# A change to a kernel

A Trainium2 kernel in Tile for eight cores. Each change is traced through the code before it is run; then its result is given, and at the end why.

## The inputs

From the reference program:

~~~python
D_MODEL = 1024
BATCH = 1
SEQ = 1024
DEPTH = 1
CHUNK = 64
N_META = 16
META_PAD = CHUNK - N_META
A_HEADS = 6
A_DK = 64
A_DV = 64
A_WIDTH = A_HEADS * A_DV
B_HEADS = 6
B_HEADDIM = 64
B_WIDTH = B_HEADS * B_HEADDIM
B_GROUPS = 2
B_DSTATE = 128
B_CONV = 4
B_CONV_DIM = B_WIDTH + 2 * B_GROUPS * B_DSTATE
C_GROUPS = 16
C_GROUP_CH = 16
C_WIDTH = C_GROUPS * C_GROUP_CH
C_STATE = 64
D_MIX = A_WIDTH + B_WIDTH + C_WIDTH
D_FF = 4 * D_MODEL
SPLITS = (A_WIDTH, A_WIDTH, A_WIDTH, A_WIDTH, B_WIDTH, B_CONV_DIM, B_HEADS, C_WIDTH)
D_IN = sum(SPLITS)
ALPHA = (2 * DEPTH) ** 0.25
BETA = (8 * DEPTH) ** -0.25
LN_EPS = 1e-5
RMS_EPS = 1e-6
S5_MAX_RE = -1e-4
kernel_name = 'hybrid_hgrn2_ssd_s5_deepnorm'
_first_inputs = setup_float32
_narrow_inputs = setup_float32
~~~

The reference program's inputs, by name, type and shape, before any split over the cores:

~~~text
x: bfloat16 [1, 1024, 1024]
meta_tokens: bfloat16 [16, 1024]
w_in: bfloat16 [1, 1024, 3078]
hgrn_lb_logits: bfloat16 [1, 384]
hgrn_norm_w: bfloat16 [1, 64]
m2_conv_w: bfloat16 [1, 4, 896]
m2_conv_b: bfloat16 [1, 896]
m2_dt_bias: bfloat16 [1, 6]
m2_a_log: bfloat16 [1, 6]
m2_d: bfloat16 [1, 6]
m2_norm_w: bfloat16 [1, 384]
s5_a_re: bfloat16 [1, 16, 64]
s5_a_im: bfloat16 [1, 16, 64]
s5_log_dt: bfloat16 [1, 16]
s5_b_re: bfloat16 [1, 16, 64, 16]
s5_b_im: bfloat16 [1, 16, 64, 16]
s5_c_re: bfloat16 [1, 16, 16, 64]
s5_c_im: bfloat16 [1, 16, 16, 64]
s5_d: bfloat16 [1, 256]
s5_glu_w: bfloat16 [1, 256, 256]
s5_glu_b: bfloat16 [1, 256]
w_out: bfloat16 [1, 1024, 1024]
ln1_g: bfloat16 [1, 1024]
ln1_b: bfloat16 [1, 1024]
w_mlp_in: bfloat16 [1, 1024, 4096]
w_mlp_out: bfloat16 [1, 4096, 1024]
ln2_g: bfloat16 [1, 1024]
ln2_b: bfloat16 [1, 1024]
~~~

## The kernel

This version passes the check below. Parts that the changes do not touch are left out, as marked.

~~~python
import math
import numpy as np
import ml_dtypes
import concourse.bass as bass
from concourse import mybir
AF = mybir.ActivationFunctionType
OP = mybir.AluOpType
AX = mybir.AxisListType
BF = mybir.dt.bfloat16
F32 = mybir.dt.float32
ALPHA = 2.0 ** 0.25
SH = ("core_a", "core_b", "hbm")
SYNC = lambda: mybir.DependencyInfo(mybir.DependencyClass.Sync, mybir.DependencyReason.DATA)
def input_shard_spec():
    return {
        "s5_a_re": (None, SH, None),
        "s5_a_im": (None, SH, None),
        "s5_log_dt": (None, SH),
        "s5_b_re": (None, SH, None, None),
        "s5_b_im": (None, SH, None, None),
        "s5_c_re": (None, SH, None, None),
        "s5_c_im": (None, SH, None, None),
        "s5_d": (None, SH),
    }
def _const_bf():
    a = np.zeros((128, 8, 128), np.float32)
    i = np.arange(128)
    s, t = i[:, None], i[None, :]
    for l in range(5):
        h = 1 << l
        a[:, l] = (s // (2 * h) == t // (2 * h)) & (s % (2 * h) < h) & (t % (2 * h) >= h)
    a[:, 5] = s == t
    a[:, 6] = s <= t
    a[:, 7] = s > t
    return a.reshape(128, 1024).astype(ml_dtypes.bfloat16)
def _rank_table():
    t = np.zeros((8, 17), np.float32)
    for r in range(8):
        t[r, 0] = r == 0
        t[r, 1:9] = np.arange(8) < r
        t[r, 9:17] = 1.0 - t[r, 1:9]
    return t
def _iota_row():
    row = np.concatenate([np.arange(9), 8.0 * np.arange(130)])
    p, c = np.arange(128)[:, None], np.arange(32)[None, :]
    return np.concatenate([np.tile(row, (128, 1)), p // 64 == c // 16], axis=1).astype(np.float32)
def kernel(tc, ins, outs):
    nc = tc.nc
    V, A, T, G, SP = nc.vector, nc.scalar, nc.tensor, nc.gpsimd, nc.sync
    GRP = [list(range(8))]
    id_d = nc.inline_tensor(np.eye(128).astype(ml_dtypes.bfloat16), name="id_d")
    cbf_d = nc.inline_tensor(_const_bf(), name="cbf_d")
    rk_d = nc.inline_tensor(_rank_table(), name="rk_d")
    io_d = nc.inline_tensor(_iota_row(), name="io_d")
    with tc.sbuf_pool(name="sb", bufs=1) as sb, tc.sbuf_pool(name="wr", bufs=9) as wr, \
            tc.psum_pool(name="ps", bufs=1) as pp:
        TAG = dict(agr="tA9", hid="tA9", dg="tB8", lnr="tB8", sw="tC9", lh="tC9", xp="t2a", u4="u4", hn="t2a", mt="t2b", h1T="t2b",
                   xo="t2c", fo="t2c", um="t2d", yT="t2d", s5m5="s5m1", s5m6="s5m2", s5m7="s5m3", s5m8="s5m4",
                   osq="tst", yb="gs", yy="hT", n2="hT", y2="xb", osq2="fP", gl="s5args", gl2="trig", zse="lt", ydz="c32", sc6="tA",
                   z1="s5m1", z2="s5m2", zy="s5m3", oa="sq_")
        def st(shape, dt, name):
            return sb.tile(shape, dt, name=name, tag=TAG.get(name, name))
        def pt(shape, dt, tag, bufs):
            return pp.tile(shape, dt, name="ps_" + tag, tag=tag, bufs=bufs)
        def small(shape, dt, name, src, eng=None):
            t = st(shape, dt, name)
            (eng or SP).dma_start(out=t[:], in_=src)
            return t
        win = ins["w_in"][0].rearrange("(k p) c -> p k c", p=128)
        last = []
        def wload(src, cols, nk, split, depth=2):
            t = wr.tile([128, nk, cols], BF, name="w", tag="w")
            step = nk // split
            for i in range(split):
                d = SP.dma_start(out=t[:, i * step:(i + 1) * step, :], in_=src[:, i * step:(i + 1) * step, :])
                if len(last) >= depth:
                    tc.add_manual_dep(d.ins, last[-depth].ins.name, SYNC(), reason="throttle")
                last.append(d)
                if spacing[0]:
                    next_small()
            return t
        wo_v = ins["w_out"][0].rearrange("(k p) c -> p k c", p=128)
        w1_v = ins["w_mlp_in"][0].rearrange("(k p) c -> p k c", p=128)
        w2_v = ins["w_mlp_out"][0].rearrange("(k p) c -> p k c", p=128)
        w_o, w1, w2 = [], [], []
        jobs = [(w_o, wo_v[:, 4 * i:4 * i + 4, :], 1024, 4) for i in range(2)]
        jobs += [(w1, w1_v[:, :, 512 * i:512 * i + 512], 512, 8) for i in range(8)]
        jobs += [(w2, w2_v[:, 4 * i:4 * i + 4, :], 1024, 4) for i in range(8)]
        gate_op = []
        def prefetch(n):
            for _ in range(n):
                if jobs:
                    if len(jobs) <= 16 and not gate_op:
                        held[0] += 1
                        continue
                    dst, src, cols, nk = jobs.pop(0)
                    n0 = len(last)
                    dst.append(wload(src, cols, nk, 4, 3))
                    if gate_op and len(gate_op) == 1:
                        for d in last[n0:n0 + 3]:
                            tc.add_manual_dep(d.ins, gate_op[0].name, SYNC(), reason="exchange first")
                        gate_op.append(None)
                    while held[0] and gate_op:
                        held[0] -= 1
                        prefetch(1)
        held = [0]
        def sp(dst, src):
            SP.dma_start(out=dst, in_=src)
        A.preload_act_table_set("natural_log_exp_and_others")
        pid = A.partition_id()
        xo = st([128, 1024], BF, "xo")
        xp = st([16, 1024], BF, "xp")
        rk = st([128, 17], F32, "rk")
        x2 = ins["x"][0]
        A.dma_start(out=xp[:], in_=x2[bass.ds(((pid * 128) + 1008) % 1024, 16), :])
        A.dma_start(out=xo[:], in_=x2[bass.ds(pid * 128, 128), :])
        A.dma_start(out=rk[:], in_=rk_d[bass.ds(pid, 1), :].partition_broadcast(128))
        ldt_b = st([128, 1], BF, "ldt_b")
        for g in range(2):
            G.dma_start(out=ldt_b[g * 64:(g + 1) * 64, :], in_=ins["s5_log_dt"][0:1, g:g + 1].partition_broadcast(64))
        are_b = small([128, 1], BF, "are_b", ins["s5_a_re"][0].rearrange("g (n o) -> (g n) o", o=1), G)
        aim_b = small([128, 1], BF, "aim_b", ins["s5_a_im"][0].rearrange("g (n o) -> (g n) o", o=1), G)
        iot = small([128, 171], F32, "iot", io_d[:, :], G)
        ident = st([128, 128], BF, "ident")[:]
        mt = st([16, 1024], BF, "mt")
        cw = st([35, 128], BF, "cw")
        b6 = st([128, 2, 6], BF, "b6")
        b16 = st([128, 2, 16], BF, "b16")
        c16 = st([32, 2, 64], BF, "c16")
        s5d = st([32, 1], BF, "s5d")
        d3 = st([128, 3], BF, "d3")
        cbf = st([128, 1024], BF, "cbf")
        nwa = st([128, 64], BF, "nwa")
        nwb = st([128, 384], BF, "nwb")
        gluw = st([32, 8, 256], BF, "gluw")
        glub = st([128, 256], BF, "glub")
        ln8 = st([16, 128], BF, "ln8")
        d3s = ins["m2_d"][0:1, :].rearrange("o (m e) -> o m e", e=2)
        smalls = [
            (mt[:], ins["meta_tokens"][:, :]),
            (cw[0:28, :], ins["m2_conv_w"][0].rearrange("j (m p) -> (j m) p", p=128)),
            (cw[28:35, :], ins["m2_conv_b"][0].rearrange("(m p) -> m p", p=128)),
            (b6[:, 0, :], ins["m2_dt_bias"][0:1, :].partition_broadcast(128)),
            (b6[:, 1, :], ins["m2_a_log"][0:1, :].partition_broadcast(128)),
            (cbf[:], cbf_d[:, :]),
            (b16[:, 0, :], ins["s5_b_re"][0].rearrange("g n c -> (g n) c")),
            (b16[:, 1, :], ins["s5_b_im"][0].rearrange("g n c -> (g n) c")),
            (c16[:, 0, :], ins["s5_c_re"][0].rearrange("g c n -> (g c) n")),
            (c16[:, 1, :], ins["s5_c_im"][0].rearrange("g c n -> (g c) n")),
            (s5d[:], ins["s5_d"][0].rearrange("(c o) -> c o", o=1)),
            (d3[0:64, :], d3s[:, :, 0].partition_broadcast(64)),
            (d3[64:128, :], d3s[:, :, 1].partition_broadcast(64)),
            (nwa[:], ins["hgrn_norm_w"][0:1, :].partition_broadcast(128)),
            (nwb[:], ins["m2_norm_w"][0:1, :].partition_broadcast(128)),
            (gluw[:], ins["s5_glu_w"][0].rearrange("(r c) o -> c r o", c=32)),
            (glub[:], ins["s5_glu_b"][0:1, :].partition_broadcast(128)),
            (ln8[0:8, :], ins["ln1_g"][0].rearrange("(k p) -> k p", p=128)),
            (ln8[8:16, :], ins["ln1_b"][0].rearrange("(k p) -> k p", p=128)),
        ]
        def next_small():
            if smalls:
                sp(*smalls.pop(0))
        spacing = [False]
        w_f = wload(win[:, :, 384:768], 384, 8, 2)
        sp(ident, id_d[:, :])
        next_small()
        next_small()
        spacing[0] = True
        w_q = wload(win[:, :, 0:384], 384, 8, 2)
        w_u = wload(win[:, :, 2816:3078], 262, 8, 2)
        w_x0 = wload(win[:, :, 1920:2368], 448, 8, 2)
        w_x1 = wload(win[:, :, 2368:2816], 448, 8, 2)
        w_i = wload(win[:, :, 768:1152], 384, 8, 2)
        w_g = wload(win[:, :, 1152:1536], 384, 8, 2)
        w_z = wload(win[:, :, 1536:1920], 384, 8, 2)
        prefetch(1)
        eps = st([128, 2], F32, "eps")
        c32 = st([128, 3, 128], F32, "c32")
        tri32, up32, one32 = c32[:, 0, :], c32[:, 1, :], c32[:, 2, :]
        trib = cbf[:, 768:896]
        flag = rk[:, 0:1]
        nflag = st([128, 1], F32, "nflag")
        um = st([32, 8, 144], BF, "um")
        ur = st([32, 8, 144], BF, "ur")
        yg = st([128, 8, 32], BF, "yg")
        yr = st([128, 8, 32], BF, "yr")
        agm = st([128, 594], BF, "agm")
        agr = st([128, 8, 594], BF, "agr")
        fr = [st([128, 8, 512], BF, f"fr{i}")[:] for i in range(2)]
        h64 = lambda ap: ap.rearrange("p (h c) -> p h c", c=64)
        b64 = lambda ap, p=128: ap.unsqueeze(2).to_broadcast([p, 6, 64])
        q3 = lambda t: t[:].rearrange("p (a b) -> p a b", a=3)
        with tc.collective(replica_groups=GRP, sems=5,
                           shared_outs=[ur[:], yr[:], agr[:], fr[0], fr[1]]) as cc:
            ET = mybir.EngineType
            order = tc.manual_schedule(engines={ET.PE, ET.DVE, ET.Activation, ET.Pool})
            order.__enter__()
            def weave(a, b):
                n, m, j = len(a), len(b), 0
                for i in range(n):
                    a[i]()
                    while j < m and j * n <= (i + 1) * m - n:
                        b[j]()
                        j += 1
                for i in range(j, m):
                    b[i]()
            Sx = st([128, 432], F32, "Sx")
            shi = st([128, 6, 128], BF, "shi")
            kt = st([128, 2, 8, 32], BF, "kt")
            zero = st([128, 384], BF, "zero")
            xb = st([128, 7, 147], BF, "xb")
            xd = st([128, 2, 6], F32, "xd")
            V.memset(eps[:, 0:1], 1e-6)
            V.memset(eps[:, 1:2], 1e-5)
            V.memset(c32[:, 2, :], 1.0)
            V.memset(xd[:], 0.0)
            V.memset(Sx[:], 1.0)
            V.memset(xb[:, :, 0:3], 0.0)
            V.memset(zero[:], 0.0)
            V.memset(shi[:], 0.0)
            V.memset(kt[:], 0.0)
            sc = st([128, 24], F32, "s5sc")
            A.activation(sc[:, 2:3], ldt_b[:], AF.Exp)
            hT = st([128, 8, 144], BF, "hT")
            pxo = [pt([128, 4, 128], BF, "a", 2) for _ in range(2)]
            for k in range(8):
                T.transpose(pxo[k // 4][:, k % 4, :], xo[:, k * 128:(k + 1) * 128], ident)
            pxp = pt([128, 2, 8, 16], BF, "b", 2)
            for k in range(8):
                T.transpose(pxp[:, 0, k, :], xp[:, k * 128:(k + 1) * 128], ident[0:16, 0:16])
                T.transpose(pxp[:, 1, k, :], mt[:, k * 128:(k + 1) * 128], ident[0:16, 0:16])
            A.copy(hT[:, 0:4, 16:144], pxo[0][:])
            V.tensor_copy(hT[:, 4:8, 16:144], pxo[1][:])
            V.tensor_scalar(nflag[:], flag, -1.0, 1.0, OP.mult, OP.add)
            tmpm = st([128, 8, 16], F32, "tmpm")
            V.tensor_scalar(tmpm[:], pxp[:, 1], flag, None, OP.mult)
            V.scalar_tensor_tensor(hT[:, :, 0:16], pxp[:, 0], nflag[:], tmpm[:], OP.mult, OP.add)
            pcw = pt([128, 35], BF, "b", 2)
            T.transpose(pcw[:], cw[:], ident[0:35, 0:35])
            cwT = st([128, 35], F32, "cwT")
            V.tensor_copy(cwT[:], pcw[:])
            A.preload_act_table_set("sigmoid_and_others")
            dg = st([128, 28, 128], BF, "dg")
            dorder = [j * 7 + m for m in range(7) for j in range(4)]
            dgop = lambda e, i: (lambda: e.tensor_scalar(dg[:, i, :], ident, cwT[:, i:i + 1], None, OP.mult))
            for i in dorder[16:28]:
                dgop(G, i)()
            MAGIC = 12582912.0
            C1 = 6.28125
            C2 = float(np.float32(2 * math.pi - 6.28125))
            C3 = 2 * math.pi - 6.28125 - C2
            PI = 3.1415925
            kk = st([128, 140], F32, "s5kk")
            trig = st([128, 2, 139], F32, "trig")
            mag = st([128, 9], F32, "mag")
            ea = st([128, 6], F32, "ea")
            args = st([128, 2, 139], F32, "s5args")
            def reduce_(x, k):
                return [lambda: V.tensor_scalar(k, x, 1.0 / (2 * math.pi), MAGIC, OP.mult, OP.add),
                        lambda: V.tensor_scalar(k, k, -MAGIC, None, OP.add),
                        lambda: V.scalar_tensor_tensor(x, k, -C1, x, OP.mult, OP.add),
                        lambda: V.scalar_tensor_tensor(x, k, -C2, x, OP.mult, OP.add),
                        lambda: V.scalar_tensor_tensor(x, k, -C3, x, OP.mult, OP.add)]
            s5a = [lambda: V.tensor_copy(sc[:, 0:1], are_b[:]),
                   lambda: V.tensor_copy(sc[:, 1:2], aim_b[:]),
                   lambda: V.tensor_scalar(sc[:, 0:1], sc[:, 0:1], -1e-4, None, OP.min),
                   lambda: V.tensor_tensor(sc[:, 4:5], sc[:, 1:2], sc[:, 2:3], OP.mult),
                   lambda: V.tensor_tensor(sc[:, 3:4], sc[:, 0:1], sc[:, 2:3], OP.mult)]
            s5a += reduce_(sc[:, 4:5], kk[:, 0:1])
            s5a += [lambda: V.tensor_scalar(args[:, 0, :], iot[:, 0:139], sc[:, 4:5], None, OP.mult)]
            s5a2 = reduce_(args[:, 0, :], kk[:, 0:139])
            s5a2 += [lambda: V.tensor_scalar(args[:, 0, :], args[:, 0, :], PI, -PI, OP.min, OP.max),
                     lambda: V.scalar_tensor_tensor(args[:, 1, :], args[:, 0, :], -1.0, args[:, 0, :], OP.mult, OP.min),
                     lambda: V.tensor_scalar(args[:, 1, :], args[:, 1, :], math.pi / 2, None, OP.add)]
            weave([dgop(V, i) for i in dorder[0:16]], s5a)
            def projT(w, c0, n):
                p = pt([128, n, 144], F32, "a", 2)
                for m in range(n):
                    for k in range(8):
                        T.matmul(p[:, m, :], w[:, k, c0 + m * 128:c0 + (m + 1) * 128], hT[:, k, :],
                                 start=(k == 0), stop=(k == 7))
                return p
            fP = st([128, 432], F32, "fP")
            kb = st([128, 432], BF, "kb")
            qv = st([128, 432], BF, "qv")
            sq_ = st([128, 432], F32, "sq_")
            flat = lambda p: p[:].rearrange("p a b -> p (a b)")
            pf = projT(w_f, 0, 3)
            A.activation(fP[:], flat(pf), AF.Sigmoid)
            A.activation(kb[:], flat(pf), AF.Sigmoid, scale=-1.0)
            pq = projT(w_q, 0, 3)
            A.activation(sq_[:], flat(pq), AF.Sigmoid)
            prefetch(2)
            A.preload_act_table_set("natural_log_exp_and_others")
            b632 = st([128, 2, 6], F32, "b632")
            V.tensor_copy(b632[:], b6[:])
            pdt = pt([128, 2, 6], F32, "b", 2)
            for k in range(8):
                T.matmul(pdt[:, 0, :], hT[:, k, 16:144], w_u[:, k, 0:6], start=(k == 0), stop=(k == 7))
            for k in range(8):
                T.matmul(pdt[0:16, 1, :], hT[:, k, 0:16], w_u[:, k, 0:6], start=(k == 0), stop=(k == 7))
            pu = pt([128, 2, 144], F32, "c", 2)
            for m in range(2):
                for k in range(8):
                    T.matmul(pu[:, m, :], w_u[:, k, 6 + m * 128:134 + m * 128], hT[:, k, :], start=(k == 0), stop=(k == 7))
            prefetch(1)
            G.tensor_copy(c32[:, 0:2, :], cbf[:, 768:1024].rearrange("p (a b) -> p a b", a=2))
            X = [st([128, 432], BF, f"X{l}") for l in range(7)]
            def view(t, l):
                h = 1 << l
                if l <= 3:
                    v = t[:].rearrange("p (n two h) -> p n two h", two=2, h=h)
                    return (lambda e: v[:, :, e, :]), (lambda e: v[:, :, e, h - 1:h].to_broadcast([128, 432 // (2 * h), h]))
                v = t[:].rearrange("p (a b) -> p a b", a=3)[:, :, 16:144].rearrange("p a (n two h) -> p a n two h", two=2, h=h)
                n = 128 // (2 * h)
                if n == 1:
                    return (lambda e: v[:, :, 0, e, :]), (lambda e: v[:, :, 0, e, h - 1:h].to_broadcast([128, 3, h]))
                return (lambda e: v[:, :, :, e, :]), (lambda e: v[:, :, :, e, h - 1:h].to_broadcast([128, 3, n, h]))
            def level(l):
                Pv, Pb = view(fP, l)
                Sv, _ = view(Sx, l)
                Xv, _ = view(X[l], l)
                qq, _ = view(qv, l)
                kk_, _ = view(kb, l)
                return [lambda: V.tensor_tensor(Xv(0), kk_(0), Sv(0), OP.mult),
                        lambda: V.tensor_tensor(Sv(0), Sv(0), Pb(1), OP.mult),
                        lambda: V.tensor_tensor(Xv(1), qq(1), Pv(1), OP.mult),
                        lambda: V.tensor_tensor(Pv(1), Pv(1), Pb(0), OP.mult)]
            xa = st([128, 2, 6], F32, "xa")
            xe = st([128, 2, 6], F32, "xe")
            dtt = st([128, 2, 6], F32, "dtt")
            dA = st([128, 2, 6], F32, "dA")
            tA = st([128, 6, 128], F32, "tA")
            lv0 = level(0)
            for op in lv0[:2]:
                op()
            V.tensor_tensor(xd[:, 0, :], pdt[:, 0, :], b632[:, 0, :], OP.add)
            V.tensor_tensor(xd[0:16, 1, :], pdt[0:16, 1, :], b632[0:16, 0, :], OP.add)
            V.scalar_tensor_tensor(xa[:], xd[:], -1.0, xd[:], OP.mult, OP.min)
            A.activation(xe[:], xa[:], AF.Exp)
            A.activation(xe[:], xe[:], AF.Ln, bias=1.0)
            A.activation(ea[:], b632[:, 1, :], AF.Exp)
            A.activation(mag[:], iot[:, 0:9], AF.Exp, scale=sc[:, 3:4])
            for m in range(2):
                for s4 in range(4):
                    A.copy(um[:, 4 * m + s4, :], pu[32 * s4:32 * s4 + 32, m, :])
            i0 = cc.remote_dma_broadcast_einops(ur[:], um[:], remote_sem=cc.sems[0], rearrange="R p S f -> S p R f")
            cc.wait_inc(cc.sems[0], i0, acquire=[ur[:]])
            V.tensor_tensor(qv[:], flat(pq), sq_[:], OP.mult)
            weave(lv0[2:] + level(1), s5a2)
            for op in level(2):
                op()
            V.scalar_tensor_tensor(dtt[:], xd[:], 0.0, xe[:], OP.max, OP.add)
            V.scalar_tensor_tensor(dA[:], dtt[:], -1.0, ea[:].unsqueeze(1).to_broadcast([128, 2, 6]), OP.mult, OP.mult)
            xc = st([128, 7, 144], BF, "xc")
            wcol = [(w_x0, 0), (w_x0, 128), (w_x0, 256), None, (w_x1, 64), (w_x1, 192), (w_x1, 320)]
            lt = st([128, 6, 128], BF, "lt")
            GR = ((0, 1, 2), (3, 4, 5), (6,))
            def xproj(grp):
                p = pt([128, 3, 144], F32, "a", 2)
                for i, m in enumerate(grp):
                    if m == 3:
                        for half, (w, c0) in enumerate(((w_x0, 384), (w_x1, 0))):
                            for k in range(8):
# ... lines 365 to 370 left out
                A.copy(xb[:, grp[0]:grp[0] + len(grp), 3:147], p[:, 0:len(grp), :])
            def conv(grp):
                pcv = pt([128, 3, 144], F32, "b", 2)
                for i, m in enumerate(grp):
                    for j in range(4):
                        T.matmul(pcv[:, i, :], dg[:, j * 7 + m, :], xb[:, m, j:j + 144], start=(j == 0), stop=(j == 3))
                for i, m in enumerate(grp):
                    A.activation(xc[:, m, :], pcv[:, i, :], AF.Silu, bias=cwT[:, 28 + m:29 + m])
            for h in range(6):
                G.tensor_scalar(tA[:, h, :], tri32, dA[:, 0, h:h + 1], None, OP.mult)
            xproj(GR[0])
            xproj(GR[1])
# ... lines 383 to 397 left out
            V.tensor_tensor(ecp[:], ecp[:], dtt[0:16, 1, :], OP.mult)
            V.tensor_scalar(ecp[:], ecp[:], flag[0:16, :], None, OP.mult)
            DD = st([128, 9], F32, "DD")
            V.tensor_copy(DD[:, 3:9], ecs[:, 2, :])
# ... lines 402 to 417 left out
            for m in range(3):
                G.tensor_scalar(dgd[:, m, :], ident, d33[:, m:m + 1], None, OP.mult)
            d32 = st([32, 1], F32, "d32")
            G.tensor_copy(d32[:], s5d[:])
            drep = st([32, 4, 32], BF, "drep")
            G.tensor_scalar(drep[:], ident[0:32, 0:32].unsqueeze(1).to_broadcast([32, 4, 32]), d32[:], None, OP.mult)
            crw = craw[:].rearrange("p i g n -> p i (g n)")
            c32t = st([128, 2, 32], F32, "c32t")
            nr, den, t0, t1, sre, sim = (sc[:, i:i + 1] for i in (5, 6, 7, 10, 8, 9))
            lre, lim, bim_ = sc[:, 0:1], sc[:, 1:2], pw[:, 1, 1:2]
            s5b = [lambda: V.tensor_tensor(t0, lre, lre, OP.mult),
# ... lines 429 to 431 left out
                   lambda: V.tensor_tensor(pw[:, 1], mag[:], trig[:, 0, 0:9], OP.mult),
                   lambda: V.tensor_scalar(nr, pw[:, 0, 1:2], -1.0, None, OP.add),
                   lambda: V.tensor_scalar(npw[:], pw[:], -1.0, None, OP.mult),
                   lambda: V.tensor_tensor(t0, nr, lre, OP.mult),
                   lambda: V.tensor_tensor(t1, nr, lim, OP.mult),
# ... lines 437 to 439 left out
                   lambda: V.tensor_tensor(sim, sim, den, OP.mult),
                   lambda: V.tensor_scalar(tb[:, 0], brm[:, 1], sim, None, OP.mult),
                   lambda: V.tensor_scalar(tb[:, 1], brm[:, 0], sim, None, OP.mult),
                   lambda: V.scalar_tensor_tensor(bb[:, 0], brm[:, 0], sre, tb[:, 0], OP.mult, OP.subtract),
                   lambda: V.scalar_tensor_tensor(bb[:, 1], brm[:, 1], sre, tb[:, 1], OP.mult, OP.add)]
# ... lines 445 to 511 left out
            for a in range(3):
                V.scalar_tensor_tensor(agm[:, a * 64:a * 64 + 64], spre[:, a * 64:a * 64 + 64], DD[:, a:a + 1], psa[0][:, a, :], OP.mult, OP.add)
            i2 = cc.remote_dma_broadcast_einops(agr[:], agm[:], remote_sem=cc.sems[2], repeat="R p f -> S p R f")
            cc.wait_inc(cc.sems[2], i2, acquire=[agr[:]])
            gs = st([128, 384], F32, "gs")
            gw = st([128, 384], F32, "gw")
            zs = st([128, 384], F32, "zs")
            def gate(w, t):
                p = pt([128, 384], F32, "a", 2)
                for k in range(8):
                    T.matmul(p[:], hT[:, k, 16:144], w[:, k, :], start=(k == 0), stop=(k == 7))
                A.activation(t[:], p[:], AF.Silu)
# ... lines 524 to 533 left out
            for b in range(4):
                src = ur[:].rearrange("p r (j t) -> p t r j", t=8)
                for hf in range(2):
                    A.copy(u4[32 * b:32 * b + 32, hf], src[:, 7 - 4 * hf - b])
            def bc(ap, n):
                return ap.unsqueeze(1).to_broadcast([128, n, 32])
            def bp(ap, n):
                return ap.unsqueeze(2).to_broadcast([128, n, 32])
            cp = st([128, 2, 9, 32], BF, "cp")
            bpw = st([128, 2, 8, 32], BF, "bpw")
# ... lines 544 to 578 left out
            for a in range(3):
                for e in range(2):
                    r = slice(e * 64, e * 64 + 64)
                    x5, x6 = q3(X[5])[r, a, 16:144], q3(X[6])[r, a, 16:144]
                    T.matmul(phi[e][0:32, a, 32:64], x5[:, 0:32], x5[:, 32:64], start=True, stop=True)
# ... lines 584 to 601 left out
            def gram(h):
                a, e = h // 2, h % 2
                r = slice(e * 64, e * 64 + 64)
                sm = sb.tile([128, 6, 128], BF, name="sm", tag="sm", bufs=3)
                pgs = []
                for j0 in (0, 3):
                    pg = pt([128, 3, 128], F32, "c" if h % 2 else "a", 2)
                    for j in range(3):
                        l = j0 + j
                        lh = q3(X[l])[r, a, 16:144] if l < 5 else q3(kb)[r, a, 16:144]
                        rh = q3(X[l])[r, a, 16:144] if l < 5 else q3(qv)[r, a, 16:144]
                        T.matmul(pg[:, j, :], lh, rh, start=True, stop=True)
                    pgs.append(pg)
                return sm, pgs
            def mask(sm, pgs, h, extra):
                m3 = lambda j0: cbf[:, j0 * 128:j0 * 128 + 384].rearrange("p (a b) -> p a b", a=3)
                g1 = sb.tile([128, 3, 128], BF, name="g1", tag="g1", bufs=2)
                A.copy(g1[:], pgs[1][:])
                ops = []
                if h % 2:
                    g0 = sb.tile([128, 3, 128], BF, name="g0", tag="g1", bufs=2)
                    A.copy(g0[:], pgs[0][:])
                    ops.append(lambda: V.tensor_tensor(sm[:, 3:6, :], g1[:], m3(3), OP.mult))
                    ops.append(lambda: V.tensor_tensor(sm[:, 0:3, :], g0[:], m3(0), OP.mult))
                else:
                    ops.append(lambda: V.tensor_tensor(sm[:, 0:3, :], pgs[0][:], m3(0), OP.mult))
                    ops.append(lambda: V.tensor_tensor(sm[:, 3:6, :], g1[:], m3(3), OP.mult))
                weave(ops, list(extra))
            def av(h, sm):
                a, e = h // 2, h % 2
                v_ = vm[:, h * 64:h * 64 + 64]
                for l in range(6):
                    T.matmul(po[e][:, a, :], sm[:, l, :], v_, start=False, stop=False)
            sms = {}
            def gm(h, extra=()):
                sm, pgs = gram(h)
                mask(sm, pgs, h, extra)
                sms[h] = sm
            gm(0)
# ... lines 641 to 691 left out
            for b in range(4):
                r = slice(32 * b, 32 * b + 32)
                A.copy(kt[r, 1, 3 - b:8, :], pk[r, 0:5 + b, :])
                A.copy(kt[r, 0, 7 - b:8, :], pk[r, 0:1 + b, :])
            gm(3, wops)
            av(2, sms[2])
            sw = st([128, 7, 576], BF, "sw")
            for R in (5, 0, 1, 6, 2, 3, 4):
                (G if R in (5, 6) else V).tensor_tensor(
                    sw[:, R, :].rearrange("p (h c) -> p h c", c=64),
                    agr[:, R, 0:576].rearrange("p (h c) -> p h c", c=64),
                    wq[:, R, :].unsqueeze(2).to_broadcast([128, 9, 64]), OP.mult)
            gm(4)
            av(3, sms[3])
            gm(5)
            av(4, sms[4])
            ydz = st([128, 384], F32, "ydz")
            V.tensor_tensor(ydz[:], pyd[:], zs[:], OP.mult)
            ygv = yg[:].rearrange("p s (h j) -> p h s j", h=2)
            py = pt([128, 2, 128], F32, "b", 2)
            for ho in range(2):
                terms = [(kt[:, 1, 4 * ho:4 * ho + 4, :], u4o[1])]
                if ho:
                    terms.append((kt[:, 0, 4:8, :], u4o[0]))
                terms += [(cp[:, i, 1 + 4 * ho:5 + 4 * ho, :], xst[:, i]) for i in range(2)]
                for n_, (lh, rh) in enumerate(terms):
                    T.matmul(py[:, ho, :], lh.rearrange("p t c -> p (t c)"), rh, start=(n_ == 0), stop=(n_ == len(terms) - 1))
            A.activation(ygv, py[:].rearrange("p h (s j) -> p h s j", s=8), AF.Gelu_apprx_tanh)
            i1 = cc.remote_dma_broadcast_einops(yr[:], yg[:], remote_sem=cc.sems[1], rearrange="R p S f -> S p R f")
            cc.wait_inc(cc.sems[1], i1, acquire=[yr[:]])
            av(5, sms[5])
            pyo = [pt([128, 192], F32, t, 2) for t in ("b", "c")]
            RS = [7, 0, 1, 5, 2, 3, 4, 6]
            def comb(R):
                for h in range(6):
                    a, r = h // 2, slice((h % 2) * 64, (h % 2) * 64 + 64)
                    rhs = sw[r, R, a * 64:a * 64 + 64] if R < 7 else spre[r, a * 64:a * 64 + 64]
                    T.matmul(po[h % 2][:, a, :], qt[r, a, 16:144], rhs, start=False, stop=(R == 6 and a == 2))
                for g in range(2):
                    rhs = sw[:, R, 192 + 192 * g:384 + 192 * g] if R < 7 else spre[:, 192 + 192 * g:384 + 192 * g]
                    T.matmul(pyo[g][:], xc[:, 5 + g, 16:144], rhs, start=(R == 7), stop=(R == 6))
            for R in RS[:4]:
                comb(R)
            yy = st([128, 1024], BF, "yy")
            y2 = st([32, 8, 128], BF, "y2")
            y2v = y2[:].rearrange("p r (j h b) -> p b r h j", h=2, b=4)
            for b in range(4):
                src = yr[32 * b:32 * b + 32].rearrange("p r (h j) -> p r h j", h=2)
                for hf in range(2):
                    (A.copy if hf else V.tensor_copy)(y2v[:, b, :, hf], src[:, :, hf])
            pgl = pt([128, 256], F32, "a", 2)
            for R in range(8):
                T.matmul(pgl[:], y2[:, R, :], gluw[:, R, :], start=(R == 0), stop=(R == 7))
            pyn = pt([128, 256], BF, "a", 2)
            for R in range(8):
                T.transpose(pyn[:, 32 * R:32 * R + 32], y2[:, R, :], ident[0:32, 0:32])
            gl = st([128, 256], F32, "gl")
            gl2 = st([128, 256], F32, "gl2")
            for R in RS[4:]:
                comb(R)
            V.tensor_tensor(gl[:], pgl[:], glub[:], OP.add)
            A.activation(gl2[:], gl[:], AF.Tanh, scale=0.5)
            A.preload_act_table_set("sqrt_and_others")
            V.tensor_scalar(gl2[:], gl2[:], 0.5, 0.5, OP.mult, OP.add)
            V.tensor_tensor(yy[:, 768:1024], gl2[:], pyn[:], OP.mult)
            oa = st([128, 384], F32, "oa")
            yb = st([128, 384], F32, "yb")
            osq = st([128, 384], F32, "osq")
            osq2 = st([128, 384], F32, "osq2")
            ss = st([128, 8], F32, "ss")
            ev = lambda t, e: t[:].rearrange("p (a e c) -> p a e c", e=2, c=64)[:, :, e, :]
            for e in range(2):
                A.activation(ev(osq, e), po[e][:], AF.Square)
            for g in range(2):
                V.tensor_tensor(yb[:, 192 * g:192 * g + 192], pyo[g][:], zse[:, 192 * g:192 * g + 192], OP.mult)
            V.tensor_tensor(yb[:], yb[:], ydz[:], OP.add)
            V.tensor_reduce(ss[:, 0:6], h64(osq[:]), AX.X, OP.add)
            A.activation(osq2[:], yb[:], AF.Square)
            A.activation(ss[:, 0:6], ss[:, 0:6], AF.Sqrt, bias=eps[:, 0:1], scale=1.0 / 64)
            for e in range(2):
                V.tensor_tensor(ev(oa, e), po[e][:], ev(gw, e), OP.mult)
            V.tensor_reduce(ss[:, 6:8], osq2[:].rearrange("p (g c) -> p g c", g=2), AX.X, OP.add)
            A.activation(ss[:, 6:8], ss[:, 6:8], AF.Sqrt, bias=eps[:, 0:1], scale=1.0 / 192)
            V.reciprocal(ss[:, 0:6], ss[:, 0:6])
            V.tensor_tensor(h64(yy[:, 0:384]), h64(oa[:]), b64(ss[:, 0:6]), OP.mult)
            V.reciprocal(ss[:, 6:8], ss[:, 6:8])
            for g in range(2):
                V.scalar_tensor_tensor(yy[:, 384 + 192 * g:576 + 192 * g], yb[:, 192 * g:192 * g + 192], ss[:, 6 + g:7 + g],
                                       nwb[:, 192 * g:192 * g + 192], OP.mult, OP.mult)
            lnr = st([128, 4, 1024], BF, "lnr")
            for i, nm in enumerate(("ln1_g", "ln1_b", "ln2_g", "ln2_b")):
                SP.dma_start(out=lnr[:, i, :], in_=ins[nm][0:1, :].partition_broadcast(128))
            AH = 1.1875
            ida = st([128, 2, 128], BF, "ida")
            G.tensor_scalar(ida[:, 0, :], ident, AH, None, OP.mult)
            G.tensor_scalar(ida[:, 1, :], ident, ALPHA - AH, None, OP.mult)
            pl8 = pt([128, 16], BF, "c", 2)
            T.transpose(pl8[:], ln8[:], ident[0:16, 0:16])
            lnT = st([128, 16], F32, "lnT")
            A.copy(lnT[:], pl8[:])
            pm = [pt([128, 512], F32, t, 1) for t in ("d", "e")]
            for i in range(2):
                for j in range(2):
                    T.matmul(pm[i][:], ida[:, j, :], xo[:, i * 512:i * 512 + 512], start=(j == 0), stop=False)
            yT = st([128, 8, 128], BF, "yT")
            for k0, n, eng, tg in ((0, 3, A.copy, "a"), (6, 2, A.copy, "a"), (3, 3, V.tensor_copy, "b")):
                pyT = pt([128, 3, 128], BF, tg, 2)
                for k in range(n):
                    T.transpose(pyT[:, k, :], yy[:, (k0 + k) * 128:(k0 + k + 1) * 128], ident)
                eng(yT[:, k0:k0 + n, :], pyT[:, 0:n, :])
            KO = (0, 1, 2, 6, 7, 3, 4, 5)
            for i in range(2):
                for k in KO:
                    T.matmul(pm[i][:], yT[:, k, :], w_o[k // 4][:, k % 4, i * 512:i * 512 + 512], start=False, stop=(k == 5))
            prefetch(2)
            stt = st([128, 2, 6], F32, "l1s")
            mv = st([128, 4], F32, "l1m")
            for i in range(2):
                V.bn_stats(stt[:, i, :], pm[i][:])
            V.bn_aggr(mv[:, 0:2], stt[:].rearrange("p a b -> p (a b)"))
            A.activation(mv[:, 2:3], mv[:, 1:2], AF.Sqrt, bias=eps[:, 1:2])
            V.reciprocal(mv[:, 2:3], mv[:, 2:3])
            V.scalar_tensor_tensor(mv[:, 3:4], mv[:, 0:1], -1.0, mv[:, 2:3], OP.mult, OP.mult)
            hn = st([128, 1024], BF, "hn")
            A.activation(hn[:, 0:512], pm[0][:], AF.Identity, bias=mv[:, 3:4], scale=mv[:, 2:3])
            V.tensor_scalar(hn[:, 512:1024], pm[1][:], mv[:, 0:1], mv[:, 2:3], OP.subtract, OP.mult)
            h1T = st([128, 8, 128], BF, "h1T")
            phT = [pt([128, 5, 128], BF, "a", 2) for _ in range(2)]
            for k in (0, 4, 1, 5, 2, 6, 3, 7):
                T.transpose(phT[k >= 4][:, k % 4, :], hn[:, k * 128:(k + 1) * 128], ident)
            for k in range(4):
                A.activation(h1T[:, k, :], phT[0][:, k, :], AF.Identity, bias=lnT[:, 8 + k:9 + k], scale=lnT[:, k:k + 1])
                V.tensor_scalar(h1T[:, k + 4, :], phT[1][:, k, :], lnT[:, k + 4:k + 5], lnT[:, 12 + k:13 + k], OP.mult, OP.add)
            lh = st([128, 2, 1024], F32, "lh")
            h1 = lh[:, 0, :]
            G.tensor_tensor(h1, hn[:], lnr[:, 0, :], OP.mult)
            G.tensor_tensor(h1, h1, lnr[:, 1, :], OP.add)
            hid = st([128, 32, 128], BF, "hid")
            KM = (0, 4, 1, 5, 2, 6, 3, 7)
            for i in range(8):
                p = pt([128, 4, 128], F32, "c" if i % 2 else "b", 2)
                for j in range(4):
                    for n_, k in enumerate(KM):
                        T.matmul(p[:, j, :], w1[i][:, k, j * 128:j * 128 + 128], h1T[:, k, :], start=(n_ == 0), stop=(n_ == 7))
                rl = sb.tile([128, 4, 128], BF, name="rl", tag="rl", bufs=2)
                prefetch(1)
                A.activation(rl[:], p[:], AF.Relu)
                V.tensor_tensor(hid[:, 4 * i:4 * i + 4, :], rl[:], rl[:], OP.mult)
            pf2 = [pt([128, 512], F32, t, 1) for t in ("d", "e")]
            def mlp2(k, i):
                T.matmul(pf2[i][:], hid[:, k, :], w2[k // 4][:, k % 4, i * 512:i * 512 + 512], start=(k == 0), stop=(k == 31))
            for k in range(28):
                for i in range(2):
                    mlp2(k, i)
            for i in range(2):
                for k in range(28, 32):
                    mlp2(k, i)
            r2 = lh[:, 1, :]
            fo = st([128, 1024], BF, "fo")
            st2 = st([128, 2, 6], F32, "l2s")
            mv2 = st([128, 4], F32, "l2m")
            for i in range(2):
                s = slice(i * 512, i * 512 + 512)
                V.scalar_tensor_tensor(r2[:, s], h1[:, s], ALPHA, pf2[i][:], OP.mult, OP.add)
                V.bn_stats(st2[:, i, :], r2[:, s])
            V.bn_aggr(mv2[:, 0:2], st2[:].rearrange("p a b -> p (a b)"))
            A.activation(mv2[:, 2:3], mv2[:, 1:2], AF.Sqrt, bias=eps[:, 1:2])
            V.reciprocal(mv2[:, 2:3], mv2[:, 2:3])
            V.scalar_tensor_tensor(mv2[:, 3:4], mv2[:, 0:1], -1.0, mv2[:, 2:3], OP.mult, OP.mult)
            n2 = st([128, 1024], BF, "n2")
            for i in range(2):
                for hh in range(2):
                    s = slice(i * 512 + hh * 256, i * 512 + hh * 256 + 256)
                    A.activation(n2[:, s], r2[:, s], AF.Identity, bias=mv2[:, 3:4], scale=mv2[:, 2:3])
                    V.tensor_tensor(n2[:, s], n2[:, s], lnr[:, 2, s], OP.mult)
                    V.tensor_tensor(fo[:, s], n2[:, s], lnr[:, 3, s], OP.add)
                s = slice(i * 512, i * 512 + 512)
                inc = cc.remote_dma_broadcast_einops(fr[i], fo[:, s], remote_sem=cc.sems[3 + i], repeat="R p f -> S p R f")
                cc.wait_inc(cc.sems[3 + i], inc, acquire=[fr[i]])
            ov = outs[0][0].rearrange("(r p) d -> p r d", p=128)
            for i in range(2):
                s = slice(i * 512, i * 512 + 512)
                SP.dma_start(out=ov[:, :, s], in_=fr[i])
            order.__exit__(None, None, None)
~~~

## The check

Each version is built for the chip and then run in the instruction-level simulator with its race detector on. The run must end, and the outputs must be finite and agree with the reference within bounds. A version can fail by a data race, a semaphore race, a deadlock, NaN or inf, wrong values, a read of memory that it has not written, or a refusal by the build. The simulator fills memory that was never written with NaN and refuses most reads of bytes that still belong to an earlier tile. Tile gives a tile its slot at its first write; tiles of one tag take their slots in the order in which the code first writes them, while other ready work may be reordered; a deadlock over slots is found when the kernel is built.

## Change 1, to the kernel above

~~~diff
--- before.py
+++ after.py
@@ -3,6 +3,12 @@
 import ml_dtypes
 import concourse.bass as bass
 from concourse import mybir
+from concourse.libnrt import (
+    TRN2_NUM_CORES_PER_NODE,
+    PhysicalAddress,
+    get_dma_mask_from_physical,
+    logical_to_physical_core_id,
+)
 AF = mybir.ActivationFunctionType
 OP = mybir.AluOpType
 AX = mybir.AxisListType
@@ -22,6 +28,10 @@
         "s5_c_im": (None, SH, None, None),
         "s5_d": (None, SH),
     }
+def _to_root(core, node):
+    src, dst = (logical_to_physical_core_id(c, node_id_4=node, trn_type="TRN2") for c in (core, core - core % 8))
+    pa = PhysicalAddress.from_phys(dst)
+    return pa.rid, pa.pnc, get_dma_mask_from_physical(src, dst)
 def _const_bf():
     a = np.zeros((128, 8, 128), np.float32)
     i = np.arange(128)
@@ -186,7 +196,7 @@
         yr = st([128, 8, 32], BF, "yr")
         agm = st([128, 594], BF, "agm")
         agr = st([128, 8, 594], BF, "agr")
-        fr = [st([128, 8, 512], BF, f"fr{i}")[:] for i in range(2)]
+        fr = [st([128, 7, 512], BF, f"fr{i}")[:] for i in range(2)]
         h64 = lambda ap: ap.rearrange("p (h c) -> p h c", c=64)
         b64 = lambda ap, p=128: ap.unsqueeze(2).to_broadcast([p, 6, 64])
         q3 = lambda t: t[:].rearrange("p (a b) -> p a b", a=3)
@@ -866,10 +876,18 @@
                     V.tensor_tensor(n2[:, s], n2[:, s], lnr[:, 2, s], OP.mult)
                     V.tensor_tensor(fo[:, s], n2[:, s], lnr[:, 3, s], OP.add)
                 s = slice(i * 512, i * 512 + 512)
-                inc = cc.remote_dma_broadcast_einops(fr[i], fo[:, s], remote_sem=cc.sems[3 + i], repeat="R p f -> S p R f")
-                cc.wait_inc(cc.sems[3 + i], inc, acquire=[fr[i]])
+            order.__exit__(None, None, None)
             ov = outs[0][0].rearrange("(r p) d -> p r d", p=128)
-            for i in range(2):
-                s = slice(i * 512, i * 512 + 512)
-                SP.dma_start(out=ov[:, :, s], in_=fr[i])
-            order.__exit__(None, None, None)
+            got = sum(_to_root(core, 0)[2].bit_count() for core in range(1, 8))
+            for arm in tc.SwitchCoreId([ET.Pool, ET.SP], n=2 * TRN2_NUM_CORES_PER_NODE):
+                rank = arm.logical % 8
+                if rank:
+                    rid, pnc, mask = _to_root(arm.logical, arm.node_id_4)
+                    for i in range(2):
+                        cc.remote_dma(fr[i][:, rank - 1, :], fo[:, i * 512:i * 512 + 512], remote_sem=cc.sems[3 + i],
+                                      pid=pnc, routing_id=rid, dma_engine_mask=mask)
+                else:
+                    SP.dma_start(out=ov[:, 0, :], in_=fo[:])
+                    for i in range(2):
+                        cc.wait_inc(cc.sems[3 + i], got, acquire=[fr[i]])
+                        SP.dma_start(out=ov[:, 1:8, i * 512:i * 512 + 512], in_=fr[i])
~~~

### Trace

1. The hunks in order.
 - Imports: four names from `concourse.libnrt`; no buffers.
 - `_to_root(core, node)`: returns a routing id, a physical core number and a DMA engine mask for the path from `core` to `core - core % 8`.
 - `fr`: each tile goes from `[128, 8, 512]` to `[128, 7, 512]` BF; tags `fr0`, `fr1`, still listed in `shared_outs`.
 - Final exchange: two broadcasts, two all-core waits and two output DMAs go. `order.__exit__` moves up. A switch over core ids comes in: ranks 1 to 7 send `fo` halves with `cc.remote_dma` on `cc.sems[3]` and `cc.sems[4]`; rank 0 writes its own `fo`, waits for `got`, and writes the rest.
 - No PSUM bank and no matmul changes.

2. Space and shape. Each `fr` tile held 8·512·2 = 8192 bytes per partition and now holds 7168, so the total falls by 2048 bytes. The view `fr[i][:, rank - 1, :]` is `[128, 512]`: rank 1 gives slot 0, rank 4 gives slot 3, rank 7 gives slot 6. The source `fo[:, i*512:i*512+512]` is `[128, 512]` too: columns 0:512, then 512:1024. All in bounds, and both sides are BF.

3. Does the output cover every row on rank 0? `ov` is `outs[0][0]` rearranged to `p r d`, so row `r*128+p`. Rank 0 writes `ov[:, 0, :]` from `fo`, `[128, 1024]`. Then for i = 0 it writes `ov[:, 1:8, 0:512]` from `fr[0]`, `[128, 7, 512]`, and for i = 1 columns 512:1024. Slot `rank - 1` lands at r = rank. The three writes are disjoint and together cover 8·128 rows of 1024 columns. Rank r owns rows r·128, as `bass.ds(pid * 128, 128)` loads them, so the mapping agrees.

4. Does `fo` hold its final bytes when sent? The last writer is `V.tensor_tensor(fo[:, s], n2[:, s], lnr[:, 3, s], OP.add)`, four times over 256-column slices: 0:256, 256:512, 512:768, 768:1024. Remote sends and the SP DMA read `fo` afterwards under the same tile, so the tracked read-after-write gives the wait on the Vector engine. `fo` shares tag `t2c` with `xo`, whose last read is the `ida` matmul long before. Nothing writes `fo` after the sends. Closed.

5. The slots on the root. Could two senders overlap, or could a sender reach memory still in use? The seven slots are disjoint and each is written once per half. The tags `fr0` and `fr1` have no other tile, so no earlier tile owns those bytes on any rank. The tiles remain in `shared_outs`, whose addresses the senders use as the destination. Rank 0 itself never writes `fr`; its reads follow `cc.wait_inc(..., acquire=[fr[i]])`.

6. Semaphore count. `got` sums `bit_count()` of the mask for cores 1 to 7. In arm `rank`, exactly one `remote_dma` goes to `cc.sems[3]` and one to `cc.sems[4]`, both with that arm's `mask`. If each engine in the mask posts one increment, each semaphore ends at the sum over seven senders, equal to `got`. For example, a mask with m bits for rank 4 contributes m to sem 3 and m to sem 4. The Trainium skill's DMA page says that a DMA's engines finish independently and that only the full increment means that all data landed; waiting for the complete sum of all seven satisfies this, since no partial set of senders can reach it. A smaller real increment would hang and a larger one would allow an early pass; the call's increment rule is not printed, but the sum is deliberately over the masks handed to the same call, which is consistent with it.

7. Could another increment meet those waits? `cc.sems` 0, 1 and 2 serve `ur`, `yr` and `agr`. Sems 3 and 4 previously served only the removed broadcasts, and now serve only these sends. On ranks 1 to 7 nothing is sent to sems 3 and 4 and nobody waits on them. `sems=5` still covers the indices.

8. Does `got`, computed with node 0, match other arms? The switch has `n = 2 * TRN2_NUM_CORES_PER_NODE` arms, and `_to_root` in an arm uses `arm.node_id_4`. For eight cores, logical 0 to 7, the root is 0 and the terms match the sum directly. For an eight-core group elsewhere the mask sizes could differ, which the printed code does not settle; the check here is an eight-core run.

9. The removed waits. On ranks 1 to 7 the two `wait_inc` calls and output DMAs vanish. Do later readers need them? `fr` has no reader there. Could a sender finish while its DMA still reads `fo`? Nothing after the switch reuses that tile, and Tile's tail drains outstanding work. On rank 0 the waits stay before each read.

10. The engines. The switch names `ET.Pool` and `ET.SP`; SP issues plain DMAs, which is legal, and DRAM and SBUF are the only memories. The manual schedule listed PE, DVE, Activation and Pool and is exited before the switch, so the branch is not inside the manual order. Pool's preceding work, the `h1` multiply and add, is older and independent of `fo`. The leftover `s = slice(...)` has no effect.

11. Cyclic waiting. Senders wait on nothing from the root in this phase beyond the collective's readiness. The root waits on seven senders, each of which reaches the switch after its own exchanges. No cycle appears.

12. Unwritten output on ranks 1 to 7. Their `outs` is never written by this code, whereas before each rank wrote the whole result. Whether a copy from a non-root rank is compared is not stated. The design gathers everything onto rank 0, whose copy is complete, so the result fails only if other ranks' copies are read.

13. Weighing. Shapes, slots, rows, data order and the semaphore sum all agree on eight cores. The riskiest new access is the root's read of `fr[i]`, closed by `cc.wait_inc(cc.sems[3 + i], got, acquire=[fr[i]])` with the complete sum. The remaining doubts are the per-call increment and which ranks' outputs are compared. The forecast is a pass.

Verdict before the run: it passes the check (chance of passing: 69 in 100).

### Result

The version passed the check.

## Why change 1 passed

A near version read memory that it had not written, or went out of bounds:

~~~text
concourse.bass_interp.WorkerFailure: Worker process crashed during simulation: 2 (exit code 1), 3 (exit code 1), 4 (exit code 1), 5 (exit code 1), 6 (exit code 1), 7 (exit code 1), 8 (exit code 1)
Worker 2 raised RuntimeError: Attempt to read data for sbuf tensor fr0_193 (id: 45) accessed memory that's uninitialized
(The other workers' errors are in this exception's `raised`, and on stderr.)
~~~

From that version to this one:

~~~diff
--- before.py
+++ after.py
@@ -3,4 +3,5 @@
 import ml_dtypes
 import concourse.bass as bass
+from concourse import mybir
 from concourse.libnrt import (
     TRN2_NUM_CORES_PER_NODE,
@@ -9,5 +10,4 @@
     logical_to_physical_core_id,
 )
-from concourse import mybir
 AF = mybir.ActivationFunctionType
 OP = mybir.AluOpType
@@ -29,6 +29,6 @@
         "s5_d": (None, SH),
     }
-def _to_root(core):
-    src, dst = (logical_to_physical_core_id(c, node_id_4=0, trn_type="TRN2") for c in (core, core - core % 8))
+def _to_root(core, node):
+    src, dst = (logical_to_physical_core_id(c, node_id_4=node, trn_type="TRN2") for c in (core, core - core % 8))
     pa = PhysicalAddress.from_phys(dst)
     return pa.rid, pa.pnc, get_dma_mask_from_physical(src, dst)
@@ -878,18 +878,16 @@
                 s = slice(i * 512, i * 512 + 512)
             order.__exit__(None, None, None)
-            got = [sum(_to_root(core)[2].bit_count() for core in range(1, 8))] * 2
-            for arm in tc.SwitchCoreId([ET.Pool], n=TRN2_NUM_CORES_PER_NODE):
+            ov = outs[0][0].rearrange("(r p) d -> p r d", p=128)
+            got = sum(_to_root(core, 0)[2].bit_count() for core in range(1, 8))
+            for arm in tc.SwitchCoreId([ET.Pool, ET.SP], n=2 * TRN2_NUM_CORES_PER_NODE):
                 rank = arm.logical % 8
                 if rank:
-                    rid, pnc, mask = _to_root(arm.logical)
+                    rid, pnc, mask = _to_root(arm.logical, arm.node_id_4)
                     for i in range(2):
                         cc.remote_dma(fr[i][:, rank - 1, :], fo[:, i * 512:i * 512 + 512], remote_sem=cc.sems[3 + i],
                                       pid=pnc, routing_id=rid, dma_engine_mask=mask)
                 else:
+                    SP.dma_start(out=ov[:, 0, :], in_=fo[:])
                     for i in range(2):
-                        cc.wait_inc(cc.sems[3 + i], got[i], acquire=[fr[i]])
-            ov = outs[0][0].rearrange("(r p) d -> p r d", p=128)
-            SP.dma_start(out=ov[:, 0, :], in_=fo[:])
-            for i in range(2):
-                s = slice(i * 512, i * 512 + 512)
-                SP.dma_start(out=ov[:, 1:8, s], in_=fr[i])
+                        cc.wait_inc(cc.sems[3 + i], got, acquire=[fr[i]])
+                        SP.dma_start(out=ov[:, 1:8, i * 512:i * 512 + 512], in_=fr[i])
~~~

The easiest break is a rank that reads `fr` without anyone having written it there. Every send goes to rank 0: `_to_root` takes `core - core % 8` as destination, so ranks 1 to 7 never receive `fr`.

The near version placed `SP.dma_start(out=ov[:, 1:8, s], in_=fr[i])` after the switch, so all ranks ran it. Its message names `fr0_193` as uninitialized and lists workers 2 to 8. Worker 1 is absent; it is likely rank 0, counted from one. The wait did not protect them: a read after the join waits for the largest count announced in any arm, and the join pads the other arms up to that count, so on ranks 1 to 7 the reads proceed over bytes nobody wrote. This version puts that DMA in the `else` arm, with `ET.SP` added to the switch, so only rank 0 reads `fr`.

On rank 0 the read is right because `cc.wait_inc(cc.sems[3 + i], got, acquire=[fr[i]])` stands before it. Later reads of `fr[i]` wait for `got`, the sum over all seven senders' masks. Slots `rank - 1` run 0 to 6 and land in `ov[:, 1:8, ...]`; `fo` fills `ov[:, 0, :]`. The reading rule is the check's, shown by the message. A chip run is not run.

The trace in hindsight. Steps 5 and 9 decided it: rank 0 reads `fr` behind the acquire, and for ranks 1 to 7 "`fr` has no reader there".

Step 10 is false in calling Pool's `h1` work "independent of `fo`": `h1` feeds `r2`, `r2` feeds `n2`, and `n2` feeds `fo`. The tracked dependencies still order it, so the finding stands.

Step 7 is false in saying that on ranks 1 to 7 nobody waits on sems 3 and 4: the join pads those arms up to the count announced in rank 0's arm, and the end of the kernel waits for every announced count. The padding satisfies that wait, so the finding stands.

Step 6 guessed one increment per mask engine; the pass agrees with that for eight cores. Step 12's doubt is settled for this check: outputs left unwritten on ranks 1 to 7 did not fail it. Step 8's other groups remain not run.

To carry over. When an all-rank broadcast becomes a gather to one rank, check that every read of the receive buffer sits in the arm of the rank that receives it, behind a count covering all senders.
